# A change to a kernel

A Trainium2 kernel in raw Bass. Each change is traced through the code before it is run; then its result is given, and at the end why.

## The inputs

From the reference program:

~~~python
D_MODEL = 1024
BATCH = 1
SEQ = 2048
DEPTH = 1
DEC_BATCH = 8
DEC_SEQ = 4
PAST_LEN = 2048
PAGE_SIZE = 128
W_GROUP = D_MODEL // 4
D_MIX = 4 * W_GROUP
N_HEADS = 4
HEAD_DIM = W_GROUP // N_HEADS
N_IN_COLS = 9 * W_GROUP
CONV_A = 4
CONV_B = 3
RGLRU_C = 8.0
POOL_WINDOWS = (2, 4, 8, 16)
POOL_BUF = max(POOL_WINDOWS) - 1
POOL_GROUP = W_GROUP // len(POOL_WINDOWS)
D_FF = 4 * D_MODEL
Q_BLOCK = 128
SB_BIAS_INIT = -7.0
ALPHA = (2.0 * DEPTH) ** 0.25
BETA = (8.0 * DEPTH) ** -0.25
LN_EPS = 1e-5
kernel_name = "hybrid_parallel_heads_decode_step"
~~~

The reference program's inputs, by name, type and shape:

~~~text
x_prompt: float32 [1, 2048, 1024]
x_sample: float32 [8, 4, 1024]
cache_k: float32 [1, 160, 128, 4, 64]
cache_v: float32 [1, 160, 128, 4, 64]
state_rglru_h: float32 [1, 8, 256]
state_conv_a: float32 [1, 8, 3, 256]
state_conv_b: float32 [1, 8, 2, 256]
state_pool: float32 [1, 8, 15, 256]
page_table: int32 [8, 16]
ln_in_g: float32 [1024]
ln_in_b: float32 [1024]
w_in: float32 [1, 1024, 2304]
conv_a_w: float32 [1, 4, 256]
conv_a_b: float32 [1, 256]
lru_wa: float32 [1, 4, 64, 64]
lru_ba: float32 [1, 256]
lru_wx: float32 [1, 4, 64, 64]
lru_bx: float32 [1, 256]
lru_lambda: float32 [1, 256]
conv_b_w: float32 [1, 3, 256]
sb_bias: float32 [1, 4]
pool_w: float32 [1, 4, 64, 64]
pool_scale: float32 [1, 256]
w_out: float32 [1, 1024, 1024]
ln1_g: float32 [1, 1024]
ln1_b: float32 [1, 1024]
w_ff1: float32 [1, 1024, 4096]
w_ff2: float32 [1, 4096, 1024]
ln2_g: float32 [1, 1024]
ln2_b: float32 [1, 1024]
~~~

## The kernel

This version passes the check below. Parts that the changes do not touch are left out, as marked.

~~~python
from contextlib import ExitStack, contextmanager
import numpy as np
import concourse.bass as bass
from concourse import mybir
F32 = mybir.dt.float32
F32R = mybir.dt.float32r
I32 = mybir.dt.int32
ACT = mybir.ActivationFunctionType
ALU = mybir.AluOpType
P = 128
D = 1024
KT = D // P
SEQ = 2048
DECB, DECT = 8, 4
SMP = DECB * DECT
TOK = SEQ + SMP
BLK = 416
NB = TOK // BLK
ROW = 104
# ... lines 20 to 26 stand in the diff
NPG = 16
PAST = NPG * PAGE
QT = SEQ // P
CHW = 512
ALPHA = 2.0 ** 0.25
EPS = 1e-5
# ... lines 33 to 36 left out
ORDER = [(g, c) for g in (XA, GA, XB, GC, GB, XP, K, V, Q) for c in (0, 1)]
AT = {gc: n for n, gc in enumerate(ORDER)}
K0 = AT[K, 0]
PCW, PCB, PBA, PBX, PLAM, PBW, PSC, PINV, NPV = 0, 4, 5, 6, 7, 8, 11, 12, 13
# ... lines 41 to 52 stand in the diff
    return sum(-(-(m % QT + 1) // 4) for m in range(n))
def build(nc, x_all, w_all, pvec, lnp, rows2, gates_a, gates_x, poolw, sbh, sbr, masks, ident_d, ck, cv, ptab,
          st_h, st_a, st_b, st_p, y_out, kv_out, so_out):
    ctx = ExitStack()
    with ctx:
        def sb(name, shape, dt=F32, stack=ctx):
            return stack.enter_context(nc.sbuf_tensor(name, shape, dt))
        def sem(name):
            return ctx.enter_context(nc.semaphore(name))
        proj_d = nc.dram_tensor("proj_scratch", (NC_IN, P, TOK), F32, kind="Internal").ap()
        x1_d = nc.dram_tensor("x1_scratch", (KT, P, TOK), F32, kind="Internal").ap()
        y_d = nc.dram_tensor("mixed_scratch", (KT, P, TOK), F32, kind="Internal").ap()
        vn_d = nc.dram_tensor("vnew_scratch", (SMP, 2 * P), F32, kind="Internal").ap()
        PS = ctx.enter_context(nc.psum_tensor("PS", [P, 8, 512], F32))
        ident = sb("ident", [P, P])
        raw = sb("w_raw", [P, 2, KT * P])
        wh = sb("w_hi", [P, 2, KT * P], F32R)
        wl = sb("w_lo", [P, 2, KT * P], F32R)
        pv = sb("pv", [P, 2, NPV])
        ln_gb = sb("ln_gb", [P, 4, KT])
# ... lines 73 to 76 left out
        bn = sb("bn", [P, 4, 2, 6])
        mv = sb("mv", [P, 4, 2])
        var = sb("var", [P, 4])
        std = sb("std", [P, 4])
        rstd = sb("rstd", [P, 4])
        nmr = sb("nmr", [P, 4])
# ... lines 83 to 85 left out
        with ExitStack() as e1:
            xh = sb("x_hi", [P, KT, TOK], F32R, e1)
            xl = sb("x_lo", [P, KT, TOK], F32R, e1)
            with ExitStack() as e:
                xin = sb("xin", [P, NR, D], F32, e)
                nat1 = sb("nat1", [P, NR, D], F32, e)
# ... lines 92 to 111 left out
        with ExitStack() as e:
# ... lines 113 to 115 left out
            vN = sb("vN", [P, QT, P], F32, e)
            sP = sb("sP", [P, 2, SEQ], F32, e)
            nP = sb("nP", [P, 2, SEQ], F32, e)
            pP = sb("pP", [P, SEQ + 1], F32, e)
# ... lines 120 to 136 stand in the diff
        s_xin, s_t1st = sem("xin_in"), sem("x1_stored")
        s_ve, s_std, s_nmr = sem("var_made"), sem("std_made"), sem("nmr_made")
        s_nat = sem("tile_normalised")
        s_bt = sem("back_transposed")
        s_xh, s_xf, s_xl = sem("x_hi_made"), sem("x_full_made"), sem("x_lo_made")
# ... lines 142 to 166 left out
        s_yin, s_x1in = sem("y_in"), sem("x1_in")
        s_yh, s_yl = sem("y_hi_made"), sem("y_lo_made")
        s_step, s_oev, s_ft = sem("step_done"), sem("outproj_evacuated"), sem("forward_transposed")
        s_r, s_hh, s_hf, s_hl = sem("relu_made"), sem("h_hi_made"), sem("h_full_made"), sem("h_lo_made")
        s_fev = sem("mlp_evacuated")
        s_row, s_out, s_so = sem("row_scaled"), sem("y_stored"), sem("state_stored")
        s_rowfree = sem("nat3_free")
        def wait_apart(eng, sem, value):
            eng.wait_ge(sem, value)
            eng.nop(nofuse=True)
# ... lines 177 to 179 left out
            def up(self, ins):
                ins.then_inc(self.sem, 1)
                self.n += 1
            def sync(self):
                wait_apart(self.eng, self.sem, self.base + self.n)
            def op(self, ins):
                self.up(ins)
                self.sync()
            @contextmanager
            def loop(self, count, per):
                base, n = self.base, self.n
                with self.eng.Fori(0, count) as i:
                    self.base, self.n = base + n + i * per, 0
                    yield i
                    assert self.n == per, (self.n, per)
                self.base, self.n = base, n + count * per
        block = ctx.enter_context(nc.Block())
        @block.sync
        def _(sp):
# ... lines 199 to 202 left out
            def load_raw(slot, tile):
                sp.dma_start(raw[:, slot, :], w_all[bass.ds(tile, 1)].rearrange("o p n -> p (o n)")).then_inc(
                    s_raw[slot], 16)
# ... lines 206 to 281 left out
            with sp.Fori(0, DECB) as b:
                sp.wait_ge(s_vnuse, b + 1)
                sp.dma_start(vnew[:, :], vn_d[bass.ds(b * DECT, DECT)]).then_inc(s_vnin, 16)
                for c in range(4):
# ... lines 286 to 288 left out
                    for g in range(4):
                        sp.dma_start(vpg[:, c % 2, g, :], cv[bass.ds(ids[g], 1)].rearrange("o p n -> p (o n)")).then_inc(
                            s_vin[c % 2], 16)
            sp.wait_ge(s_yse, 4)
            for c in range(2):
                sp.dma_start(y_d[4 + c, :, SEQ:TOK], ycs[:, c, :]).then_inc(s_yst, 16)
# ... lines 295 to 298 left out
            with sp.Fori(0, 2) as hp:
                sp.wait_ge(s_pair, hp + 1)
                sp.dma_start(qT[:, :], proj_d[bass.ds(hp + AT[Q, 0], 1), :, 0:SEQ].rearrange("o p t -> p (o t)")).then_inc(s_qkv, 16)
                sp.dma_start(kT[:, :], kv_out[bass.ds(hp, 1), :, 0:SEQ].rearrange("o p t -> p (o t)")).then_inc(s_qkv, 16)
                sp.dma_start(vT[:, :], kv_out[bass.ds(hp + 2, 1), :, 0:SEQ].rearrange("o p t -> p (o t)")).then_inc(s_qkv, 16)
                sp.wait_ge(s_yc, hp * 32 + 32)
                sp.dma_start(y_d[bass.ds(hp + 4, 1), :, 0:SEQ].rearrange("o p t -> p (o t)"), ycT[:, :]).then_inc(s_ycs, 16)
# ... lines 306 to 325 stand in the diff
                        ins = pe.transpose(PS[:, 4 + k % 4, j * ROW:(j + 1) * ROW], nat[0:ROW, j, k * P:(k + 1) * P],
                                           ident[0:ROW, 0:ROW])
                    ins.then_inc(s_bt, 1)
            def step(slot, out, moving, first, last):
                for k in range(KT):
                    mh, ml = moving(k)
                    w_h, w_l = wh[:, slot, k * P:(k + 1) * P], wl[:, slot, k * P:(k + 1) * P]
                    pe.matmul(out, w_h, mh, start=(first and k == 0), stop=False)
                    pe.matmul(out, w_h, ml, start=False, stop=False)
                    ins = pe.matmul(out, w_l, mh, start=False, stop=(last and k == KT - 1))
                return ins
# ... lines 337 to 343 stand in the diff
                for u in range(2):
                    pe.wait_ge(s_wh, i * 2 + (u + 1))
                    pe.wait_ge(s_wl, i * 2 + (u + 1))
                    for b in range(NB):
                        pe.wait_ge(s_ev1, i * 10 + (5 * u + b + 1))
                        cols = slice(b * BLK, (b + 1) * BLK)
                        step(u, PS[:, b, 0:BLK], lambda k: (xh[:, k, cols], xl[:, k, cols]), True, True).then_inc(s_grp, 1)
            pe.wait_ge(s_const, CONST_ALL)
            pe.wait_ge(s_ev1, NB * NC_IN + NB)
            n = 0
            for c in range(2):
                for what in range(3):
                    pe.wait_ge(s_xc, 2 * c + (1 if what < 2 else 2))
                    src = mx[2] if what < 2 else mx[5]
                    for a in range(0, TOK, CHW):
# ... lines 359 to 361 left out
                        pe.matmul(PS[:, n % 4, 0:w], gsel[:, c, what, :], src[:, a:a + w], start=True, stop=True).then_inc(s_gps, 1)
# ... lines 363 to 367 left out
            for c in range(2):
                pe.transpose(PS[0:SMP, 6 + c, 0:P], kqs[:, 4 + c, :], ident[:, :]).then_inc(s_vnt, 1)
# ... lines 370 to 373 left out
            for b in range(DECB):
                for h in range(2):
                    ins = pe.matmul(PS[:, 5, 0:DECT], qsel(b, h), kqs[:, 2 + h, b * DECT:(b + 1) * DECT],
                                    start=(b == 0 and h == 0), stop=(b == DECB - 1 and h == 1))
            ins.then_inc(s_zn, 1)
            with pe.Fori(0, NPG // 4) as c:
                for b in range(DECB + 1):
                    if b < DECB:
                        pe.wait_ge(s_kin[b % 2], c * (64 * DECB // 2) + 64 * (b // 2 + 1))
                        pe.wait_ge(s_kte, c * DECB + (b + 1))
                        for h in range(2):
                            for g in range(4):
                                ins = pe.transpose(PS[:, 2 * (b % 2) + h, g * P:(g + 1) * P],
# ... lines 387 to 423 left out
            with pe.Fori(0, 2) as hp:
                pe.wait_ge(s_qkv, hp * 48 + 48)
                for g in range(4):
                    for j in range(4):
                        t = 4 * g + j
                        ins = pe.transpose(PS[:, 4 + g, j * P:(j + 1) * P], vT[:, t * P:(t + 1) * P], ident[:, :])
# ... lines 430 to 445 left out
                for n in range(2 * QT):
# ... lines 447 to 452 left out
                    groups = [list(range(a, min(a + 4, qt + 1))) for a in range(0, qt + 1, 4)]
                    def values(g, at):
                        pe.wait_ge(s_wt, hp * 80 + (at + 1))
                        for j, t in enumerate(groups[g]):
                            ins = pe.matmul(PS[HD * hl_:HD * hl_ + HD, 6 + n % 2, 0:P], vN[:, t, HD * hl_:HD * hl_ + HD],
                                            wtP[:, at % 2, j * P:(j + 1) * P], start=(t == 0), stop=(t == qt))
                        ins.then_inc(s_av, 1)
                    for g, ts in enumerate(groups):
                        if tg >= 2:
                            pe.wait_ge(s_wt, hp * 80 + (tg - 1))
                        for j, t in enumerate(ts):
                            ins = pe.transpose(PS[:, 4 + tg % 2, j * P:(j + 1) * P], sP[:, n % 2, t * P:(t + 1) * P], ident[:, :])
                        ins.then_inc(s_tr, 1)
                        if g:
                            values(g - 1, tg - 1)
                        tg += 1
# ... lines 469 to 518 stand in the diff
            def split_hi(slot, uses):
                act.wait_ge(s_raw[slot], uses * 16)
# ... lines 521 to 528 stand in the diff
            split_hi(0, 1)
            split_hi(1, 1)
            with act.Fori(0, NB) as b:
                act.wait_ge(s_ve, b + 1)
                act.activation(std[0:ROW, :], var[0:ROW, :], ACT.Sqrt).then_inc(s_std, 1)
                act.wait_ge(s_nmr, b + 1)
                for j in range(NR):
                    norm(xin[0:ROW, j, :], nat1[0:ROW, j, :], j, j)
                back_hi(b, 0, t1, lambda k: xh[:, k, bass.ds(b * BLK, BLK)])
                act.wait_ge(s_xf, b * KT + KT)
                act.dma_start(x1_d[:, :, bass.ds(b * BLK, BLK)].rearrange("k p t -> p k t"), t1[:, :, :]).then_inc(s_t1st, 16)
            act.sem_inc(s_ev1, 5)
            act.sem_inc(s_stg[0], 16)
            act.sem_inc(s_stg[1], 16)
            act.wait_ge(s_t1st, 16 * NB + 16)
            with act.Fori(0, NC_IN // 2) as i:
                for u in range(2):
                    act.wait_ge(s_stg[u], i * 16 + 16)
                    for b in range(NB):
                        act.wait_ge(s_grp, i * 10 + (5 * u + b + 1))
                        act.activation(stage[:, u, b * BLK:(b + 1) * BLK], PS[:, b, 0:BLK], ACT.Copy).then_inc(s_ev1, 1)
# ... lines 550 to 601 left out
            with act.Fori(0, 2) as hp:
# ... lines 603 to 606 left out
                def sig(n):
# ... lines 608 to 612 left out
                    for a in range(0, W, CHW):
# ... lines 614 to 617 left out
                        act.activation(nP[:, n % 2, a:a + w], PS[:, cc % 4, 0:w], ACT.Sigmoid, scale=-HD ** -0.5,
                                       bias=nbias_h[:, bass.ds(hp * 2 + hl_, 1)]).then_inc(s_sn, 1)
                        cc += 1
                sig(0)
                for n in range(2 * QT):
# ... lines 623 to 625 left out
                    for a in range(0, qt + 1, 4):
# ... lines 627 to 630 left out
                        act.activation(wtP[:, tg % 2, 0:w], PS[:, 4 + tg % 2, 0:w], ACT.Copy).then_inc(s_wt, 1)
                        tg += 1
            act.wait_ge(s_pair, 3)
            act.wait_ge(s_ycs, 48)
            act.wait_ge(s_yst, 32)
            for m in s_mst:
# ... lines 637 to 682 stand in the diff
            def split_lo(slot, n_hi):
                dve.wait_ge(s_wh, n_hi)
                dve.tensor_tensor(wl[:, slot, :], raw[:, slot, :], wh[:, slot, :].bitcast(F32), ALU.subtract).then_inc(s_wl, 1)
            def moments(srcs, width, seq):
                for j, src in enumerate(srcs):
                    for h in range(2):
                        ins = dve.bn_stats(bn[0:ROW, j, h, :], src[:, h * 512:(h + 1) * 512])
                own.up(ins)
                own.sync()
                for j in range(width):
                    ins = dve.bn_aggr(mv[0:ROW, j, :], bn[0:ROW, j, :, :])
                own.up(ins)
                own.sync()
                dve.tensor_scalar(var[0:ROW, 0:width], mv[0:ROW, 0:width, 1], EPS, None, ALU.add).then_inc(s_ve, 1)
                dve.wait_ge(s_std, seq + 1)
                own.up(dve.reciprocal(rstd[0:ROW, 0:width], std[0:ROW, 0:width]))
# ... lines 699 to 712 stand in the diff
            dve.memset(gsel[:, :, :, :], 0.0).then_inc(s_mzero, 1)
            dve.sem_inc(s_t1st, 16)
            dve.wait_ge(s_const, 32)
            split_lo(0, 1)
            split_lo(1, 2)
            with own.loop(NB, 3) as b:
                dve.wait_ge(s_xin, b * 16 + 16)
                moments([xin[0:ROW, j, :] for j in range(NR)], NR, b)
                dve.wait_ge(s_t1st, b * 16 + 16)
                cols = bass.ds(b * BLK, BLK)
                back_lo(b, 0, lambda k: t1[:, k, :], lambda k: xh[:, k, cols], lambda k: xl[:, k, cols], 0)
            with dve.Fori(0, NC_IN // 2) as i:
                for u in range(2):
                    dve.wait_ge(s_grp, i * 10 + (5 * u + 5))
                    split_lo(u, i * 2 + (u + 3))
            def op(ins):
                own.up(ins)
                own.sync()
# ... lines 731 to 838 left out
            for h in range(NH):
                rows = slice(HD * (h % 2), HD * (h % 2) + HD)
                a = (h // 2) * P + h * DECT
                dst = qbd[rows, a:a + DECB * 272].rearrange("p (b s) -> p b s", s=272)[:, :, 0:DECT]
# ... lines 843 to 853 left out
            for h in range(NH):
                rows = slice(HD * (h % 2), HD * (h % 2) + HD)
                src = PS[rows, 6 + h // 2, 0:DECB * 8].rearrange("p (b s) -> p b s", s=8)[:, :, DECT * (h % 2):DECT * (h % 2) + DECT]
# ... lines 857 to 861 left out
            dve.sem_inc(s_ycs, 16)
            dve.sem_inc(s_w, 1)
            with dve.Fori(0, 2) as hp:
# ... lines 865 to 871 left out
                for n in range(2 * QT):
# ... lines 873 to 875 left out
                    dve.tensor_tensor_scan(rev(pP[:, SEQ - W:SEQ]), rev(nP[:, n % 2, 0:W]), rev(nP[:, n % 2, 0:W]), 1.0,
                                           ALU.mult, ALU.bypass).then_inc(s_scan, 1)
                    dve.wait_ge(s_scan, hp * 32 + (n + 1))
                    dve.tensor_tensor(sP[:, n % 2, 0:W], sP[:, n % 2, 0:W], pP[:, SEQ - W + 1:SEQ + 1], ALU.mult).then_inc(s_w, 1)
                    if n >= 1:
                        result(n - 1)
                result(2 * QT - 1)
# ... lines 883 to 930 stand in the diff
            with pool.Fori(0, 2) as hp:
                for n in range(2 * QT):
                    W = (n % QT + 1) * P
                    wait_apart(pool, s_sn, hp * 80 + groups_until(n + 1))
                    for t, fill in ((sP, 0.0), (nP, 1.0)):
                        diag = t[:, n % 2, W - P:W]
                        ins = pool.affine_select(out=diag, in_=diag, compare_op=ALU.is_gt, fill=fill, base=0,
# ... lines 938 to 954 stand in the diff
def _channels(a):
    a = np.moveaxis(a, -1, 0)
    return np.ascontiguousarray(a.reshape((2, P) + a.shape[1:]))
def kernel(**inputs):
    import concourse.bacc as bacc
# ... lines 960 to 966 stand in the diff
    pvec = np.concatenate(per_channel, 1).reshape(2, P, NPV).transpose(1, 0, 2)
    lnp = np.stack([f[k].reshape(KT, P) for k in ("ln_in_g", "ln_in_b", "ln1_g", "ln1_b")]).transpose(2, 0, 1)
    rows2 = np.broadcast_to(np.stack([f["ln2_g"][0], f["ln2_b"][0]]), (P, 2, D))
    masks = np.zeros((P, DECT + 32), np.float32)
    masks[:, :DECT] = np.arange(DECT)[None] < (np.arange(P) % DECT)[:, None]
    for c in range(2):
        w = np.repeat(WINDOWS[2 * c:2 * c + 2], HD)[:, None]
        masks[:, DECT + 16 * c:DECT + 16 * c + 16] = 1.0 / np.minimum(w, np.arange(16)[None] + 1)
    n_pool = f["cache_k"].shape[1]
    arrays = {
        "x_all": np.concatenate([f["x_prompt"].reshape(SEQ, D), f["x_sample"].reshape(SMP, D)]),
        "w_all": w_all, "pvec": pvec, "lnp": lnp, "rows2": rows2,
        "gates_a": f["lru_wa"][0], "gates_x": f["lru_wx"][0], "poolw": f["pool_w"][0],
        "sbh": np.broadcast_to(f["sb_bias"][0], (P, NH)),
        "sbr": np.tile(np.repeat(f["sb_bias"][0], DECT), DECB)[:, None],
# ... lines 982 to 1010 left out
~~~

## The check

Each version is built for the chip and then run in the instruction-level simulator with its race detector on. The run must end, and the outputs must be finite and agree with the reference within bounds. A version can fail by a data race, a semaphore race, a deadlock, NaN or inf, wrong values, a read of memory that it has not written, or a refusal by the build. The simulator fills memory that was never written with NaN and refuses most reads of bytes that still belong to an earlier tile.

## Change 1, to the kernel above

~~~diff
--- before.py
+++ after.py
@@ -20,7 +20,19 @@
 NR = BLK // ROW
 NC_IN = 18
 FT = 32
-STEPS = KT + FT + KT * (FT // KT)
+HF = FT // 2
+NN = 8
+D1 = 4
+PRO = KT + NN
+SA_, SB_ = 0, HF - NN
+SC_ = SB_ + HF
+SD_ = SC_ + HF
+SE_ = SD_ + D1
+SD2 = SE_ + KT
+SN_ = SD2 + HF - D1
+STEPS = SN_ + NN
+LAST = STEPS - KT - NN
+TOTAL = PRO + (NB - 1) * STEPS + LAST
 HD = 64
 NH = 4
 PAGE = 128
@@ -41,12 +53,15 @@
 SO_H, SO_A, SO_B, SO_P = 0, 1 + DECB, 1 + DECB + BUFA * (1 + DECB), 1 + DECB + (BUFA + BUFB) * (1 + DECB)
 SO_N = (1 + DECB) * (1 + BUFA + BUFB + BUFP)
 NAT0 = NR
+NATB = NAT0 + NR * NB
 CONST_ALL = 16 * 18
 def ext_of(tile, halo):
     a = SEQ + halo
     return tile[:, a:a + DECB * (halo + DECT)].rearrange("p (b t) -> p b t", b=DECB)
 def new_of(tile):
     return tile[:, SEQ:TOK].rearrange("p (b t) -> p b t", b=DECB)
+def tile_of(t, k):
+    return t[:, bass.ds(k, 1), :].rearrange("p o t -> p (o t)")
 def rev(ap):
     return ap[:, ::-1]
 def groups_until(n):
@@ -120,17 +135,17 @@
             wtP = sb("wtP", [P, 2, CHW], F32, e)
             ycT = sb("ycT", [P, SEQ], F32, e)
         with ExitStack() as e:
-            hh = sb("h_hi", [P, FT, BLK], F32R, e)
-            hl = sb("h_lo", [P, FT, BLK], F32R, e)
+            hh = sb("h_hi", [P, HF, BLK], F32R, e)
+            hl = sb("h_lo", [P, HF, BLK], F32R, e)
             ah = sb("a_hi", [P, KT, BLK], F32R, e)
             al = sb("a_lo", [P, KT, BLK], F32R, e)
-            t3 = sb("t3", [P, KT, BLK], F32, e)
-            nat3 = sb("nat3", [P, NR * D], F32, e)
+            xr = sb("x_residual", [P, KT, BLK], F32, e)
+            acc = sb("mlp_sum", [P, KT, BLK], F32, e)
+            nat3 = sb("nat3", [P, NR, D], F32, e)
+            yin = sb("y_block", [P, KT, BLK], F32, e)
             rbuf = sb("rbuf", [P, 2, BLK], F32, e)
             hf = sb("hf", [P, BLK], F32, e)
             gb2 = sb("gb2", [P, 2, D], F32, e)
-        nat3t = nat3[:, :].rearrange("p (j d) -> p j d", j=NR)
-        yin = nat3[:, 0:KT * BLK].rearrange("p (k t) -> p k t", k=KT)
         s_const = sem("const_in")
         s_raw = [sem("raw_in0"), sem("raw_in1")]
         s_wh, s_wl = sem("w_hi_made"), sem("w_lo_made")
@@ -306,20 +321,26 @@
             sp.wait_ge(s_pair, 3)
             sp.wait_ge(s_ycs, 48)
             const(gb2[:, :, :], rows2)
-            with sp.Fori(0, NB) as b:
-                with sp.Fori(0, (STEPS - 2) // 2) as i:
+            def load_step(n, tile, u):
+                sp.wait_ge(s_wl, n + (NC_IN - 1))
+                load_raw(u, tile)
+            W0 = NC_IN + PRO
+            with sp.Fori(1, PRO // 2) as i:
+                for u in range(2):
+                    load_step(i * 2 + u, i * 2 + (NC_IN + u), u)
+            with sp.Fori(0, NB - 1) as b:
+                with sp.Fori(0, STEPS // 2) as i:
                     for u in range(2):
-                        sp.wait_ge(s_wl, b * STEPS + i * 2 + (NC_IN + u + 1))
-                        load_raw(u, i * 2 + (NC_IN + 2 + u))
-                for u in range(2):
-                    sp.wait_ge(s_wl, b * STEPS + (NC_IN + STEPS - 2 + u + 1))
-                    load_raw(u, NC_IN + u)
+                        load_step(b * STEPS + i * 2 + (PRO + u), i * 2 + (W0 + u), u)
+            for first, count, skip in ((0, SE_, 0), (SE_, LAST - SE_, KT)):
+                with sp.Fori(0, count // 2) as i:
+                    for u in range(2):
+                        load_step(i * 2 + (PRO + (NB - 1) * STEPS + first + u), i * 2 + (W0 + first + skip + u), u)
             sp.wait_ge(s_out, 16 * NR * NB)
         @block.tensor
         def _(pe):
-            def back(b, base):
-                nat = nat1 if base == 0 else nat3t
-                for k in range(KT):
+            def back(b, base, nat, ks=range(KT)):
+                for k in ks:
                     if k >= 4:
                         pe.wait_ge(s_xf, b * KT + (base + k - 3))
                     for j in range(NR):
@@ -337,7 +358,7 @@
             pe.wait_ge(s_const, 32)
             with pe.Fori(0, NB) as b:
                 pe.wait_ge(s_nat, b * NR + (NAT0 + NR))
-                back(b, 0)
+                back(b, 0, nat1)
             pe.wait_ge(s_xh, NB * KT)
             pe.wait_ge(s_xl, NB * KT)
             with pe.Fori(0, NC_IN // 2) as i:
@@ -469,50 +490,114 @@
                     values(len(groups) - 1, tg - 1)
                 pe.wait_ge(s_yc, hp * 32 + 32)
                 pe.sem_inc(s_pair, 1)
-            with pe.Fori(0, NB) as b:
-                pe.wait_ge(s_yh, b * 2 + 2)
-                pe.wait_ge(s_yl, b * 2 + 2)
+            def weights(n):
+                pe.wait_ge(s_wh, n + (NC_IN + 1))
+                pe.wait_ge(s_wl, n + (NC_IN + 1))
+            a_parts = lambda k: (ah[:, k, :], al[:, k, :])
+            def out_proj(n, blk, before_first):
+                pe.wait_ge(s_yh, blk * 2 + 2)
+                pe.wait_ge(s_yl, blk * 2 + 2)
                 for s in range(KT):
-                    pe.wait_ge(s_wh, b * STEPS + (NC_IN + s + 1))
-                    pe.wait_ge(s_wl, b * STEPS + (NC_IN + s + 1))
-                    if s >= 4:
-                        pe.wait_ge(s_oev, b * KT + (s - 3))
-                    step(s % 2, PS[:, s % 4, 0:BLK], lambda k: (ah[:, k, :], al[:, k, :]), True, True).then_inc(s_step, 1)
-                def forward(pair, done):
-                    pe.wait_ge(s_nat, done)
-                    for jj in range(2):
-                        j = 2 * pair + jj
-                        for k in range(KT):
-                            ins = pe.transpose(PS[0:ROW, 4 + 2 * jj + k // 4, (k % 4) * P:(k % 4 + 1) * P],
-                                               t3[:, k, j * ROW:(j + 1) * ROW], ident[:, :])
-                    ins.then_inc(s_ft, 1)
-                pe.wait_ge(s_oev, b * KT + KT)
-                for pair in range(2):
-                    forward(pair, b * 8 + (NAT0 + NR * NB + 2 * pair))
-                pe.wait_ge(s_nat, b * 8 + (NAT0 + NR * NB + 4))
-                back(b, NB * KT)
-                pe.wait_ge(s_xh, b * KT + (NB * KT + KT))
-                wait_apart(pe, s_xl, b * KT + (NB * KT + KT))
-                with pe.Fori(0, FT // 4) as i:
+                    weights(n + s)
+                    if s < 4:
+                        before_first(s)
+                    else:
+                        pe.wait_ge(s_oev, blk * KT + (s - 3))
+                    step(s % 2, PS[:, s % 4, 0:BLK], a_parts, True, True).then_inc(s_step, 1)
+            def ffn1(n, f, u):
+                weights(n)
+                pe.wait_ge(s_r, f + 1)
+                step(u % 2, PS[:, u % 4, 0:BLK], a_parts, True, True).then_inc(s_step, 1)
+            def ffn2(n, o, h, u, free, before=lambda q: None):
+                for q in range(2):
+                    before(q)
+                    weights(n + q)
+                    pe.wait_ge(s_hh, h + KT * (q + 1))
+                    pe.wait_ge(s_hl, h + (KT * (q + 1) + 1))
+                    if q == 0:
+                        pe.wait_ge(s_fev, o + 1)
+                        free()
+                    step(q, PS[:, u % 4, 0:BLK], lambda k: (hh[:, KT * q + k, :], hl[:, KT * q + k, :]),
+                         q == 0, q == 1).then_inc(s_step, 1)
+            def forward(src, lnb, j):
+                pe.wait_ge(s_nat, lnb + (NATB + j - 1))
+                for k in range(KT):
+                    bank = 4 + 2 * (j % 2) + k // 4
+                    ins = pe.transpose(PS[0:ROW, bank, (k % 4) * P:(k % 4 + 1) * P], src[:, k, j * ROW:(j + 1) * ROW], ident[:, :])
+                ins.then_inc(s_ft, 1)
+            def back1(blk, lnb, q):
+                if q == 0:
+                    pe.wait_ge(s_nat, lnb + (NATB + NR))
+                back(blk, NB * KT, nat3, range(2 * q, 2 * q + 2))
+            def split_x1(blk):
+                pe.wait_ge(s_xh, blk * KT + (NB * KT + KT))
+                wait_apart(pe, s_xl, blk * KT + (NB * KT + KT))
+            def ffn_body(b, n):
+                with pe.Fori(0, (HF - NN) // 4) as i:
                     for u in range(4):
-                        pe.wait_ge(s_wh, b * STEPS + i * 4 + (NC_IN + KT + u + 1))
-                        pe.wait_ge(s_wl, b * STEPS + i * 4 + (NC_IN + KT + u + 1))
-                        pe.wait_ge(s_r, b * FT + i * 4 + (u + 1))
-                        step(u % 2, PS[:, u, 0:BLK], lambda k: (ah[:, k, :], al[:, k, :]), True, True).then_inc(s_step, 1)
-                pe.wait_ge(s_hh, b * FT + FT)
-                wait_apart(pe, s_hl, b * FT + (FT + 1))
-                with pe.Fori(0, KT // 2) as i:
-                    for u in range(2):
-                        pe.wait_ge(s_fev, b * KT + i * 2 + (u + 1))
-                        for q in range(4):
-                            s = 4 * u + q
-                            pe.wait_ge(s_wh, b * STEPS + i * 8 + (NC_IN + KT + FT + s + 1))
-                            pe.wait_ge(s_wl, b * STEPS + i * 8 + (NC_IN + KT + FT + s + 1))
-                            step(s % 2, PS[:, u, 0:BLK], lambda k: (hh[:, 8 * q + k, :], hl[:, 8 * q + k, :]),
-                                 q == 0, q == 3).then_inc(s_step, 1)
-                pe.wait_ge(s_fev, b * KT + (KT + 2))
-                for pair in range(2):
-                    forward(pair, b * 8 + (NAT0 + NR * NB + 4 + 2 * pair))
+                        ffn1(n + i * 4 + u, b * FT + i * 4 + (NN + u), u)
+                with pe.Fori(0, 2) as i:
+                    for u in range(4):
+                        ffn2(n + i * 8 + (SB_ + 2 * u), b * (2 * KT) + i * 4 + u, b * FT, u,
+                             lambda: pe.wait_ge(s_r, b * FT + (HF + u + 1)))
+                with pe.Fori(0, HF // 4) as i:
+                    for u in range(4):
+                        pe.wait_ge(s_fev, b * (2 * KT) + (KT + u + 1))
+                        ffn1(n + i * 4 + (SC_ + u), b * FT + i * 4 + (HF + u), u)
+            def iteration_tail(b, n):
+                ln1, ln2 = b * 8 + 4, b * 8 + 8
+                def output(o, free, before=lambda q: None):
+                    at = SD_ if o < D1 // 2 else SD2 - D1
+                    ffn2(n + (at + 2 * o), b * (2 * KT) + (KT + o), b * FT + HF, o, free, before)
+                for o in range(D1 // 2):
+                    output(o, lambda: pe.wait_ge(s_r, b * FT + (FT + o + 1)))
+                def bank_free(s):
+                    if s < D1 // 2:
+                        pe.wait_ge(s_fev, b * (2 * KT) + (KT + s + 5))
+                    else:
+                        pe.wait_ge(s_r, b * FT + (FT + s + 1))
+                out_proj(n + SE_, b + 1, bank_free)
+                def norm1(d):
+                    if d == 1:
+                        pe.wait_ge(s_oev, b * KT + 2 * KT)
+                    if 1 <= d <= NR:
+                        forward(xr, ln1, d - 1)
+                    if 6 <= d < 10:
+                        back1(b + 1, ln1, d - 6)
+                for o in range(D1 // 2, KT):
+                    output(o, lambda: pe.wait_ge(s_oev, b * KT + (KT + min(o + 5, KT))),
+                           lambda q: norm1(2 * o - D1 + q))
+                split_x1(b + 1)
+                for a in range(NN):
+                    if a == 1:
+                        pe.wait_ge(s_fev, b * (2 * KT) + (2 * KT + 4))
+                    if 1 <= a <= NR:
+                        forward(acc, ln2, a - 1)
+                    if a < 4:
+                        pe.wait_ge(s_fev, b * (2 * KT) + (KT + a + 9))
+                    ffn1(n + (SN_ + a), b * FT + (FT + a), a)
+            out_proj(0, 0, lambda s: None)
+            pe.wait_ge(s_oev, KT)
+            for j in range(NR):
+                forward(xr, 0, j)
+            for q in range(4):
+                back1(0, 0, q)
+            split_x1(0)
+            for a in range(NN):
+                ffn1(KT + a, a, a)
+            with pe.Fori(0, NB - 1) as b:
+                n = b * STEPS + PRO
+                ffn_body(b, n)
+                iteration_tail(b, n)
+            b, n = NB - 1, (NB - 1) * STEPS + PRO
+            ffn_body(b, n)
+            with pe.Fori(0, 2) as i:
+                for u in range(4):
+                    ffn2(n + (SD_ + 2 * u) + i * 8, b * (2 * KT) + KT + u + i * 4, b * FT + HF, u,
+                         lambda: pe.wait_ge(s_r, b * FT + (FT + u + 1)))
+            pe.wait_ge(s_fev, NB * 2 * KT + 4)
+            for j in range(NR):
+                forward(acc, 8 * b + 4, j)
         @block.scalar
         def _(act):
             own = Tally(act, s_act)
@@ -521,8 +606,8 @@
                 act.activation(wh[:, slot, :], raw[:, slot, :], ACT.Copy).then_inc(s_wh, 1)
             def norm(src, dst, j, col):
                 act.activation(dst, src, ACT.Identity, bias=nmr[0:ROW, col:col + 1], scale=rstd[0:ROW, col:col + 1]).then_inc(s_nat, 1)
-            def back_hi(b, base, full, hi):
-                for k in range(KT):
+            def back_hi(b, base, full, hi, ks=range(KT)):
+                for k in ks:
                     wait_apart(act, s_xf, b * KT + (base + k + 1))
                     act.activation(hi(k), full[:, k, :], ACT.Copy).then_inc(s_xh, 1)
             act.wait_ge(s_const, 32)
@@ -637,46 +722,99 @@
                 act.wait_ge(m, 32)
             act.sem_inc(s_r, 4)
             act.sem_inc(s_rowfree, 1)
-            act.sem_inc(s_ft, 1)
-            with act.Fori(0, NB) as b:
-                def hi_after(s, off):
-                    act.wait_ge(s_step, b * STEPS + s + (off + 1))
-                    slot = off % 2
-                    act.wait_ge(s_raw[slot], b * (STEPS * 8) + s * 8 + (NC_IN * 8 + 16 + (off - slot) * 8 + 16))
-                    act.activation(wh[:, slot, :], raw[:, slot, :], ACT.Copy).then_inc(s_wh, 1)
-                act.wait_ge(s_rowfree, b + 1)
-                act.wait_ge(s_ft, b * 4 + 1)
-                cols = bass.ds(b * BLK, BLK)
-                act.dma_start(yin, y_d[:, :, cols].rearrange("k p t -> p k t")).then_inc(s_yin, 16)
-                act.dma_start(t3[:, :, :], x1_d[:, :, cols].rearrange("k p t -> p k t")).then_inc(s_x1in, 16)
-                act.wait_ge(s_yin, b * 16 + 16)
+            def hi_after(n, u):
+                act.wait_ge(s_step, n + 1)
+                act.wait_ge(s_raw[u], n * 8 + (NC_IN + 4 - u) * 8)
+                act.activation(wh[:, u, :], raw[:, u, :], ACT.Copy).then_inc(s_wh, 1)
+            def cols(blk):
+                return bass.ds(blk * BLK, BLK)
+            def load_y(blk):
+                act.dma_start(yin[:, :, :], y_d[:, :, cols(blk)].rearrange("k p t -> p k t")).then_inc(s_yin, 16)
+            def load_x1(blk):
+                act.dma_start(xr[:, :, :], x1_d[:, :, cols(blk)].rearrange("k p t -> p k t")).then_inc(s_x1in, 16)
+            def split_y(blk):
+                act.wait_ge(s_yin, blk * 16 + 16)
                 for g in range(2):
                     act.activation(ah[:, 4 * g:4 * g + 4, :], yin[:, 4 * g:4 * g + 4, :], ACT.Copy).then_inc(s_yh, 1)
-                for s in range(KT):
-                    hi_after(0, s)
-                def ln_scale(seq, dsts):
-                    for pair in range(2):
-                        act.wait_ge(s_ve, b * 4 + (NB + seq + pair + 1))
-                        act.activation(std[0:ROW, 0:2], var[0:ROW, 0:2], ACT.Sqrt).then_inc(s_std, 1)
-                        act.wait_ge(s_nmr, b * 4 + (NB + seq + pair + 1))
-                        for jj in range(2):
-                            j = 2 * pair + jj
-                            norm(PS[0:ROW, 4 + 2 * jj:6 + 2 * jj, :].rearrange("p a b -> p (a b)"), nat3t[0:ROW, j, :], j, jj)
+            def ln_std(lnb, j):
+                act.wait_ge(s_ve, lnb + (NB + j + 1))
+                act.activation(std[0:ROW, j:j + 1], var[0:ROW, j:j + 1], ACT.Sqrt).then_inc(s_std, 1)
+            def ln_norm(lnb, j):
+                act.wait_ge(s_nmr, lnb + (NB + j + 1))
+                bank = 4 + 2 * (j % 2)
+                norm(PS[0:ROW, bank:bank + 2, :].rearrange("p a b -> p (a b)"), nat3[0:ROW, j, :], j, j)
+            def hidden_hi(f, at, u):
+                act.wait_ge(s_hf, f + 1)
+                act.activation(rbuf[:, u % 2, :], PS[:, u % 4, 0:BLK], ACT.Relu).then_inc(s_r, 1)
+                wait_apart(act, s_r, f + 5)
+                act.activation(tile_of(hh, at), rbuf[:, u % 2, :], ACT.Square).then_inc(s_hh, 1)
+            def back_hi1(blk, q):
+                back_hi(blk, NB * KT, xr, lambda k: ah[:, k, :], range(2 * q, 2 * q + 2))
+            def norm1_task(blk, lnb, d):
+                if 0 < d <= NR:
+                    ln_norm(lnb, d - 1)
+                if d < NR:
+                    ln_std(lnb, d)
+                if 5 <= d < 9:
+                    back_hi1(blk, d - 5)
+            load_y(0)
+            load_x1(0)
+            split_y(0)
+            for s in range(KT):
+                hi_after(s, s % 2)
+            for d in range(9):
+                norm1_task(0, 0, d)
+            for a in range(NN):
+                hi_after(KT + a, a % 2)
+                hidden_hi(a, a, a)
+            def ffn_body(b, n):
+                with act.Fori(0, (HF - NN) // 4) as i:
+                    for u in range(4):
+                        hi_after(n + i * 4 + u, u % 2)
+                        hidden_hi(b * FT + i * 4 + (NN + u), i * 4 + (NN + u), u)
+                with act.Fori(0, HF // 4) as i:
+                    for u in range(4):
+                        hi_after(n + i * 4 + (SB_ + u), u % 2)
+                yield
+                with act.Fori(0, HF // 4) as i:
+                    for u in range(4):
+                        hi_after(n + i * 4 + (SC_ + u), u % 2)
+                        hidden_hi(b * FT + i * 4 + (HF + u), i * 4 + u, u)
+            with act.Fori(0, NB - 1) as b:
+                n = b * STEPS + PRO
                 act.wait_ge(s_yl, b * 2 + 2)
-                ln_scale(0, None)
-                back_hi(b, NB * KT, t3, lambda k: ah[:, k, :])
-                with act.Fori(0, FT // 4) as i:
-                    for u in range(4):
-                        hi_after(i * 4, KT + u)
-                        act.wait_ge(s_hf, b * FT + i * 4 + (u + 1))
-                        act.activation(rbuf[:, u % 2, :], PS[:, u, 0:BLK], ACT.Relu).then_inc(s_r, 1)
-                        wait_apart(act, s_r, b * FT + i * 4 + (u + 5))
-                        act.activation(hh[:, bass.ds(i * 4 + u, 1), :].rearrange("p o t -> p (o t)"), rbuf[:, u % 2, :],
-                                       ACT.Square).then_inc(s_hh, 1)
-                with act.Fori(0, KT // 2) as i:
-                    for s in range(8):
-                        hi_after(i * 8, KT + FT + s)
-                ln_scale(2, None)
+                load_y(b + 1)
+                part = ffn_body(b, n)
+                next(part)
+                act.wait_ge(s_fev, b * (2 * KT) + (KT + 4))
+                load_x1(b + 1)
+                next(part, None)
+                split_y(b + 1)
+                for s in range(SD_, SD2):
+                    hi_after(n + s, s % 2)
+                for d in range(SN_ - SD2):
+                    hi_after(n + (SD2 + d), d % 2)
+                    if d == 1:
+                        act.wait_ge(s_rowfree, b + 1)
+                    norm1_task(b + 1, b * 8 + 4, d)
+                for a in range(NN):
+                    hi_after(n + (SN_ + a), a % 2)
+                    hidden_hi(b * FT + (FT + a), a, a)
+                    if 0 < a <= NR:
+                        ln_norm(b * 8 + 8, a - 1)
+                    if a < NR:
+                        ln_std(b * 8 + 8, a)
+            b, n = NB - 1, (NB - 1) * STEPS + PRO
+            for _ in ffn_body(b, n):
+                pass
+            with act.Fori(0, (HF - 2) // 2) as i:
+                for u in range(2):
+                    hi_after(n + i * 2 + (SD_ + u), u)
+            for j in range(NR + 1):
+                if j:
+                    ln_norm(b * 8 + 4, j - 1)
+                if j < NR:
+                    ln_std(b * 8 + 4, j)
         @block.vector
         def _(dve):
             own = Tally(dve, s_dve)
@@ -699,14 +837,16 @@
                 own.sync()
                 dve.scalar_tensor_tensor(out=nmr[0:ROW, 0:width], in0=mv[0:ROW, 0:width, 0], scalar=-1.0,
                                          in1=rstd[0:ROW, 0:width], op0=ALU.mult, op1=ALU.mult).then_inc(s_nmr, 1)
-            def back_lo(b, base, full, hi, lo, which):
-                for n in range(KT + 1):
-                    if n < KT:
-                        dve.wait_ge(s_bt, b * KT + (base + n + 1))
-                        dve.tensor_scalar(full(n), PS[:, 4 + n % 4, 0:BLK], ln_gb[:, which, n:n + 1], ln_gb[:, which + 1, n:n + 1],
+            def back_lo(b, base, full, hi, lo, which, ks=range(KT)):
+                ks = list(ks)
+                for n in range(len(ks) + 1):
+                    if n < len(ks):
+                        k = ks[n]
+                        dve.wait_ge(s_bt, b * KT + (base + k + 1))
+                        dve.tensor_scalar(full(k), PS[:, 4 + k % 4, 0:BLK], ln_gb[:, which, k:k + 1], ln_gb[:, which + 1, k:k + 1],
                                           ALU.mult, ALU.add).then_inc(s_xf, 1)
                     if n:
-                        k = n - 1
+                        k = ks[n - 1]
                         dve.wait_ge(s_xf, b * KT + (base + k + 1))
                         dve.wait_ge(s_xh, b * KT + (base + k + 1))
                         dve.tensor_tensor(lo(k), full(k), hi(k).bitcast(F32), ALU.subtract).then_inc(s_xl, 1)
@@ -883,48 +1023,115 @@
             dve.wait_ge(s_pair, 3)
             dve.wait_ge(s_ycs, 48)
             dve.sem_inc(s_hf, 2)
-            dve.sem_inc(s_fev, 2)
+            dve.sem_inc(s_fev, 4)
             dve.sem_inc(s_hl, 1)
-            with own.loop(NB, 12) as b:
-                def lo_after(s, off):
-                    dve.wait_ge(s_step, b * STEPS + s + (off + 1))
-                    split_lo(off % 2, b * STEPS + s + (NC_IN + off + 3))
-                dve.wait_ge(s_yin, b * 16 + 16)
+            def lo_after(n, u):
+                dve.wait_ge(s_step, n + 1)
+                split_lo(u, n + (NC_IN + 3))
+            def split_y(blk):
+                dve.wait_ge(s_yin, blk * 16 + 16)
                 for g in range(2):
-                    dve.wait_ge(s_yh, b * 2 + (g + 1))
+                    dve.wait_ge(s_yh, blk * 2 + (g + 1))
                     dve.tensor_tensor(al[:, 4 * g:4 * g + 4, :], yin[:, 4 * g:4 * g + 4, :], ah[:, 4 * g:4 * g + 4, :].bitcast(F32),
                                       ALU.subtract).then_inc(s_yl, 1)
-                dve.wait_ge(s_x1in, b * 16 + 16)
+            def out_proj(n, blk):
+                dve.wait_ge(s_x1in, blk * 16 + 16)
                 for s in range(KT):
-                    lo_after(0, s)
-                    dve.scalar_tensor_tensor(out=t3[:, s, :], in0=t3[:, s, :], scalar=ALPHA, in1=PS[:, s % 4, 0:BLK],
+                    lo_after(n + s, s % 2)
+                    dve.scalar_tensor_tensor(out=xr[:, s, :], in0=xr[:, s, :], scalar=ALPHA, in1=PS[:, s % 4, 0:BLK],
                                              op0=ALU.mult, op1=ALU.add).then_inc(s_oev, 1)
-                def ln_moments(seq):
-                    for pair in range(2):
-                        dve.wait_ge(s_ft, b * 4 + (seq + pair + 2))
-                        moments([PS[0:ROW, 4 + 2 * jj:6 + 2 * jj, :].rearrange("p a b -> p (a b)") for jj in range(2)], 2,
-                                b * 4 + (NB + seq + pair))
-                ln_moments(0)
-                back_lo(b, NB * KT, lambda k: t3[:, k, :], lambda k: ah[:, k, :], lambda k: al[:, k, :], 2)
-                with dve.Fori(0, FT // 4) as i:
+            def hidden_lo(f, at, u):
+                dve.wait_ge(s_r, f + 5)
+                dve.wait_ge(s_hl, f + 1)
+                dve.tensor_tensor(hf[:, :], rbuf[:, u % 2, :], rbuf[:, u % 2, :], ALU.mult).then_inc(s_hf, 1)
+                dve.wait_ge(s_hf, f + 3)
+                dve.wait_ge(s_hh, f + 1)
+                dve.tensor_tensor(tile_of(hl, at), hf[:, :], tile_of(hh, at).bitcast(F32), ALU.subtract).then_inc(s_hl, 1)
+            def ln_var(lnb, j):
+                dve.wait_ge(s_ft, lnb + (j + 1))
+                bank = 4 + 2 * (j % 2)
+                for h in range(2):
+                    ins = dve.bn_stats(bn[0:ROW, j, h, :], PS[0:ROW, bank + h, :])
+                own.up(ins)
+                own.sync()
+                own.up(dve.bn_aggr(mv[0:ROW, j, :], bn[0:ROW, j, :, :]))
+                own.sync()
+                dve.tensor_scalar(var[0:ROW, j:j + 1], mv[0:ROW, j, 1:2], EPS, None, ALU.add).then_inc(s_ve, 1)
+            def ln_nmr(lnb, j):
+                dve.wait_ge(s_std, lnb + (NB + j + 1))
+                own.up(dve.reciprocal(rstd[0:ROW, j:j + 1], std[0:ROW, j:j + 1]))
+                own.sync()
+                dve.scalar_tensor_tensor(out=nmr[0:ROW, j:j + 1], in0=mv[0:ROW, j, 0:1], scalar=-1.0,
+                                         in1=rstd[0:ROW, j:j + 1], op0=ALU.mult, op1=ALU.mult).then_inc(s_nmr, 1)
+            def norm_task(lnb, d):
+                if 0 < d <= NR:
+                    ln_nmr(lnb, d - 1)
+                if d < NR:
+                    ln_var(lnb, d)
+            def back_task(blk, d):
+                if 5 <= d < 9:
+                    back_lo(blk, NB * KT, lambda k: xr[:, k, :], lambda k: ah[:, k, :], lambda k: al[:, k, :], 2,
+                            range(2 * d - 10, 2 * d - 8))
+            def output(o, u, half):
+                dst, ps = tile_of(acc, o), PS[:, u % 4, 0:BLK]
+                if half == 0:
+                    dve.scalar_tensor_tensor(out=dst, in0=tile_of(xr, o), scalar=ALPHA, in1=ps, op0=ALU.mult,
+                                             op1=ALU.add).then_inc(s_fev, 1)
+                else:
+                    dve.tensor_tensor(dst, dst, ps, ALU.add).then_inc(s_fev, 1)
+            def ffn_body(b, n):
+                with dve.Fori(0, (HF - NN) // 4) as i:
                     for u in range(4):
-                        lo_after(i * 4, KT + u)
-                        dve.wait_ge(s_r, b * FT + i * 4 + (u + 5))
-                        dve.wait_ge(s_hl, b * FT + i * 4 + (u + 1))
-                        dve.tensor_tensor(hf[:, :], rbuf[:, u % 2, :], rbuf[:, u % 2, :], ALU.mult).then_inc(s_hf, 1)
-                        dve.wait_ge(s_hf, b * FT + i * 4 + (u + 3))
-                        dve.wait_ge(s_hh, b * FT + i * 4 + (u + 1))
-                        f = bass.ds(i * 4 + u, 1)
-                        dve.tensor_tensor(hl[:, f, :].rearrange("p o t -> p (o t)"), hf[:, :],
-                                          hh[:, f, :].rearrange("p o t -> p (o t)").bitcast(F32), ALU.subtract).then_inc(s_hl, 1)
-                with dve.Fori(0, KT // 2) as i:
-                    for u in range(2):
-                        for q in range(4):
-                            lo_after(i * 8, KT + FT + 4 * u + q)
-                        tk = t3[:, bass.ds(i * 2 + u, 1), :].rearrange("p o t -> p (o t)")
-                        dve.scalar_tensor_tensor(out=tk, in0=tk, scalar=ALPHA, in1=PS[:, u, 0:BLK],
-                                                 op0=ALU.mult, op1=ALU.add).then_inc(s_fev, 1)
-                ln_moments(2)
+                        lo_after(n + i * 4 + u, u % 2)
+                        hidden_lo(b * FT + i * 4 + (NN + u), i * 4 + (NN + u), u)
+                with dve.Fori(0, 2) as i:
+                    for u in range(4):
+                        for q in range(2):
+                            lo_after(n + i * 8 + (SB_ + 2 * u + q), q)
+                        output(i * 4 + u, u, 0)
+                with dve.Fori(0, HF // 4) as i:
+                    for u in range(4):
+                        lo_after(n + i * 4 + (SC_ + u), u % 2)
+                        hidden_lo(b * FT + i * 4 + (HF + u), i * 4 + u, u)
+                dve.wait_ge(s_fev, b * (2 * KT) + (KT + 4))
+            split_y(0)
+            out_proj(0, 0)
+            for d in range(9):
+                norm_task(0, d)
+                back_task(0, d)
+            for a in range(NN):
+                lo_after(KT + a, a % 2)
+                hidden_lo(a, a, a)
+            with own.loop(NB - 1, 24) as b:
+                n = b * STEPS + PRO
+                ffn_body(b, n)
+                split_y(b + 1)
+                for s in range(D1):
+                    lo_after(n + (SD_ + s), s % 2)
+                    if s % 2:
+                        output(s // 2, s // 2, 1)
+                out_proj(n + SE_, b + 1)
+                for d in range(SN_ - SD2):
+                    lo_after(n + (SD2 + d), d % 2)
+                    if d % 2:
+                        output((D1 + d) // 2, (D1 + d) // 2, 1)
+                    norm_task(b * 8 + 4, d)
+                    back_task(b + 1, d)
+                for a in range(NN):
+                    lo_after(n + (SN_ + a), a % 2)
+                    hidden_lo(b * FT + (FT + a), a, a)
+                    norm_task(b * 8 + 8, a)
+            b, n = NB - 1, (NB - 1) * STEPS + PRO
+            ffn_body(b, n)
+            for o in range(KT):
+                if o < KT - 1:
+                    for q in range(2):
+                        lo_after(n + (SD_ + 2 * o + q), q)
+                else:
+                    dve.wait_ge(s_step, TOTAL)
+                output(o, o, 1)
+            for d in range(NR + 1):
+                norm_task(b * 8 + 4, d)
         @block.gpsimd
         def _(pool):
             own = Tally(pool, s_pool)
@@ -938,17 +1145,19 @@
                                                  pattern=[[-1, P]], channel_multiplier=1)
                     ins.then_inc(s_msk, 1)
             pool.wait_ge(s_const, CONST_ALL + 16)
-            with own.loop(NB, NR) as b:
+            def store_rows(b, lnb):
                 for j in range(NR):
-                    pool.wait_ge(s_nat, b * 8 + (NAT0 + NR * NB + 4 + j + 1))
-                    row = nat3t[0:ROW, j, :]
-                    own.up(pool.tensor_tensor(row, row, gb2[0:ROW, 0, :], ALU.mult))
-                    own.sync()
+                    pool.wait_ge(s_nat, lnb + (NATB + j + 1))
+                    row = nat3[0:ROW, j, :]
+                    own.op(pool.tensor_tensor(row, row, gb2[0:ROW, 0, :], ALU.mult))
                     pool.tensor_tensor(row, row, gb2[0:ROW, 1, :], ALU.add).then_inc(s_row, 1)
                     pool.wait_ge(s_row, b * NR + (j + 1))
                     pool.dma_start(y_out[bass.ds(b * BLK + j * ROW, ROW)], row).then_inc(s_out, 16)
                 pool.wait_ge(s_out, b * (16 * NR) + 16 * NR)
                 pool.sem_inc(s_rowfree, 1)
+            with own.loop(NB - 1, NR) as b:
+                store_rows(b, b * 8 + 8)
+            store_rows(NB - 1, (NB - 1) * 8 + 4)
 def _tiles(w, rows, cols):
     a = w.reshape(rows, KT, P, cols, P)
     return a.transpose(3, 0, 2, 1, 4).reshape(cols * rows, P, KT * P)
@@ -960,7 +1169,11 @@
     from concourse.bass_utils import run_bass_kernel_spmd
     f = {k: np.asarray(v) for k, v in inputs.items()}
     w_in = _tiles(f["w_in"][0], 1, NC_IN)[[2 * g + c for g, c in ORDER]]
-    w_all = np.concatenate([w_in, _tiles(f["w_out"][0], 1, KT), _tiles(f["w_ff1"][0], 1, FT), _tiles(f["w_ff2"][0], 4, KT)])
+    w_o, w_1 = _tiles(f["w_out"][0], 1, KT), _tiles(f["w_ff1"][0], 1, FT)
+    w_2 = _tiles(f["w_ff2"][0], 4, KT).reshape(KT, 4, P, KT * P)
+    w_2 = [w_2[:, 2 * h:2 * h + 2].reshape(HF, P, KT * P) for h in range(2)]
+    iteration = [w_1[NN:HF], w_2[0], w_1[HF:], w_2[1][:D1], w_o, w_2[1][D1:], w_1[:NN]]
+    w_all = np.concatenate([w_in, w_o, w_1[:NN]] + iteration)
     per_channel = [f["conv_a_w"][0].T, f["conv_a_b"][0][:, None], f["lru_ba"][0][:, None], f["lru_bx"][0][:, None],
                    f["lru_lambda"][0][:, None], f["conv_b_w"][0].T, f["pool_scale"][0][:, None],
                    np.repeat(np.float32(1.0) / np.array(WINDOWS, np.float32), HD)[:, None]]
~~~

### Trace

1. The diff in order.
   - Constants: HF=16, NN=8, D1=4, PRO=16, SB_=8, SC_=24, SD_=40, SE_=44, SD2=52, SN_=64, STEPS=72, LAST=56, TOTAL=360; NATB=24; `tile_of`.
   - Buffers: `hh`/`hl` are halved; `t3` becomes `xr` and `acc`; `nat3` is 3-D; `yin` has its own bytes.
   - SP: weight loads go through `load_step`.
   - PE: a prologue, four overlapped iterations and a last part; banks 0-3 for products, 4-7 for transposes.
   - ACT: the same schedule; the `s_ft` seed is gone and the `s_rowfree` wait has moved.
   - DVE: per-row layer norm, outputs in two halves, `own.loop(NB - 1, 24)`, `s_fev` seed 4.
   - Pool: `store_rows`, looped four times plus once.
   - Host: the order of `w_all`.

2. Space. The old stage held 176000 bytes per partition. The new one holds 53248+26624+26624+16384+13312+3328+1664+8192 = 149376. It shrinks, so no space refusal. `gb2` moves down, and SP loads it after `sp.wait_ge(s_pair, 3)` and `s_ycs`. The attention buffers are finished by then. Whether an older mixer store still reads those bytes depends on omitted lines.

3. Weight order. `iteration` holds 8+16+16+4+8+12+8 = 72 tiles, after 18+16. SP loads n=2..15 from tiles 20..33, then n=16.. from tile 34. In the last block the first 44 tiles run from 34, then 12 from 34+44+8=86, which is `w_2[1][4:]` at offset 52. n ends at 359. `load_step` waits for `s_wl` ≥ n+17, the low split of step n-2. `_tiles` with rows=4 is output-major, so half h gives quarters 2h and 2h+1 per output, matching `hh[:, KT * q + k, :]`. This closes.

4. Weight handshake. `hi_after(n,u)` waits for `s_raw[u]` at 8n+(22-u)*8: n=0 gives 176 = 11 loads, and n=1 gives 8+168 = 176. Step n+2 is the 11th load of its slot, so this agrees. PE waits for n+19, and the split for step n+2 makes count n+21. The last calls reach n=304+53=357 on ACT and DVE, serving step 359. The counts close.

5. Are banks 0-3 free before each product?
   - First-half outputs wait for `s_r` ≥ 32b+17+u, which is relu 12+u with seed 4, and `s_fev` ≥ o+1, output o-4.
   - The SC_ steps wait for 16b+9+u, output 4+u.
   - `bank_free(0)` waits for 16b+13, second-half output 0; s=2 waits for 32b+35, relu 30, bank 2.
   - Output o=2 waits for `s_oev` at 8b+15, projection s=6 in bank 2.
   - `ffn1` at SN_ waits for 16b+17+a, output 4+a.
   
   Each names the last reader of its bank. Closed.

6. Can half-size `hh` be overwritten while it is read? Second-half tile 0 is written after `hi_after(n + SC_)`, so s_step ≥ n+25. The first-half products end at n+23, and the Trainium skill's TensorE page says matmuls complete in program order. Next-block tiles follow step n+64, after all second-half products. `ffn2` waits for `s_hh` at h+8 and h+16 and `s_hl` one higher (seed 1). Closed.

7. `ah`, `xr`, `acc`, `yin`. `split_y(b + 1)` follows step n+39, the last ffn1. `load_x1(b+1)` waits for `s_fev` at 16b+12, all eight first-half outputs, the last readers of `xr`. The DVE's own wait for 16b+12 covers the later read of `acc`. PE's `forward(acc, ...)` waits for 16b+20, all sixteen. `load_y(b+1)` waits for `s_yl` at 2b+2. No fault here.

8. Layer norm counts. Order: LN1(0) at base 0, LN1(b+1) at 8b+4, LN2(b) at 8b+8, last LN2(4) at 36. `forward` j waits for lnb+24+j-1, norm j-2 in the same two banks. `s_ve`, `s_std` and `s_nmr` each rise once per row from NB=5. The tally is 3 per row, 12 per norm, 24 per iteration, as the assertion demands. `mv`, `var` and the rest have one column per row.

9. Deadlock around norm 1? DVE at d=0 waits for `s_ft`, raised by the transposes PE issues before step SD2+1, whose weights were split at SD2-1. DVE at d=5 waits for `s_bt`, raised before step SD2+6, while step SD2+5 needs only the split of d=3. Row 3's norm, ACT d=4, precedes `back1` at d=6. LN2 has the same shape at SN_, and forward(acc) comes after outputs DVE has already reached. No cycle found.

10. `nat3` has three users: ACT norms write it, PE `back1` reads it, and Pool rewrites rows in place and stores them by DMA. Does every ACT write follow the previous store?
    - Pool ends each block with `pool.wait_ge(s_out, ...)` and `pool.sem_inc(s_rowfree, 1)`. With ACT's seed 1, `store_rows` for block b leaves s_rowfree = b+2.
    - ACT waits `act.wait_ge(s_rowfree, b + 1)` at d==1 inside `act.Fori(0, NB - 1)`. b=0 needs 1. b=1 needs 2, block 0 stored. b=3 needs 4, block 2 stored.
    - Within an iteration, LN2(b) overwrites what `back1` read. PE issued that before step n+64, and ACT waits for that step. Fine.

11. The last write. At the end of iteration b=3, ACT writes LN2(3) into `nat3`, and Pool starts `store_rows(3)`, which ends with s_rowfree = 5. ACT then runs `ffn_body(4, ...)`, the `hi_after` loop, and `ln_norm(b * 8 + 4, j - 1)`, writing `nat3[0:ROW, j, :]` for LN2(4). The waits on that path are `s_step`, `s_raw`, `s_hf`, `s_r`, `s_ve` and `s_nmr`. None of them requires 5 on s_rowfree.

12. Could another engine carry the order? PE's last part waits on `s_wh`, `s_wl`, `s_r`, `s_hh`, `s_hl`, `s_fev` and `s_nat`. DVE waits on `s_step`, `s_wh`, `s_r`, `s_hl`, `s_hf`, `s_hh`, `s_fev`, `s_ft`, `s_std` and its own tally. SP's loads wait on `s_wl`, and its wait on `s_out` comes after all of them. In `store_rows(3)` Pool raises only its tally, `s_row`, `s_rowfree`, and `s_out` by its DMA; none of these leads to ACT's final norms. So Pool's two multiplies/adds on row j and the DMA reading it are unordered with ACT's next write of row j. The removed loop waited `s_rowfree` ≥ b+1 for b=4 too, which was 5. The Trainium skill's DMA page says only the full completion count shows a DMA done, and here ACT never waits for it.

13. Weighing. About 56 weight steps lie between store and overwrite, so in time the values would probably be right, yet no edge orders them. A race detector that follows semaphore order should report `nat3` in every run. No earlier-met fault was found in the weight order, banks, counts or deadlock checks. The `gb2` placement stays a small unseen risk of the same class. Forecast: a data race between the block-3 row store on Pool and the final normalisation on ACT.

Verdict before the run: it fails with a data race (chance of passing: 8 in 100).

### Result

The version failed with a data race.

~~~text
RaceCondition: Single-core race (core 0)
WRITE(nat3) without proper synchronization with prior op READ(nat3) that updates y_stored to 208, but this WRITE only waited on y_stored >= 192. The prior op is SDMA packets on SWDGE queue 0 (qPoolDynamic) engines 0,1,2,3,4,5,6,7,8,9,10,11,12,13,14 (#12 on engine 0).
Prior Instruction I-11798 :  PL DMACopy out=[dt.float32@y_out_set:R[Pool_tmp_11796][[1024, 104], [1, 1024]], R64[Pool_bcreg1_lo:Pool_bcreg1_hi]] in=[dt.float32@nat3_set:[[4096, 104], [1, 1024]], R64[Pool_bcreg1_lo:Pool_bcreg1_hi]] queue=qPoolDynamic mode=Copy oob_is_err=True cce_op=AluOpType.bypass single_packet=False ant_dge_precooked=False  update:S[y_stored]+=16
Current Instruction I-9022 : ACT Activation wait:S[nmr_made]>=42 out=[dt.float32@nat3_set:[[4096, 104], [1, 1024]]] in=[dt.float32@PS_set+2048:[[4096, 104], [1, 1024]], dt.float32@nmr_set:[[4, 104], [1, 1]], dt.float32@rstd_set:[[4, 104], [1, 1]], 0] func=ActivationFunctionType.Identity  update:S[tile_normalised]++1
~~~

## Trying a fix

Step 11 names this fault: nmr_made >= 42 is 36 + NB + 1, the final norm's row 0, and y_stored 208 is store 13, block 3's first row. ACT's last s_rowfree wait, for 4, covers 192. The repair is a wait for NB before that norm.

~~~diff
--- before.py
+++ after.py
@@ -811,4 +811,5 @@
                 for u in range(2):
                     hi_after(n + i * 2 + (SD_ + u), u)
+            act.wait_ge(s_rowfree, NB)
             for j in range(NR + 1):
                 if j:
~~~

s_rowfree reaches 5 from the seed of 1 and four block stores, the last raised after Pool waits for y_stored 256. That orders every row of block 3 before the final norms. Pool needs only tile_normalised 60, which ACT has already raised, so no cycle arises; the sixth increment follows the norms. No buffer grows. The remaining risk is a hidden fault in the last norm or stores, and their printed counts agree: step 360, tile_normalised 64, y_stored 320. Chance of passing: 91 in 100.

The patched version passed the check.

The run confirms the added wait and shows no fault in the last norms and stores behind it; the patched version was not run on a chip. It cures the fault and keeps the schedule of the change. It gives up a little overlap: row 0's norm now waits for all four row stores, and the first `ln_std`, which does not touch `nat3`, waits too. The wait could also stand inside the row loop, just before `ln_norm` of row 0.

## Why change 1 failed

An engine's write must be ordered after the completion of an earlier DMA that reads the same bytes. The message applies this rule, and the Trainium skill's DMA page agrees that the completion semaphore is what orders a DMA's end. Before the change, the wait stood in a loop that ran for all `NB` blocks, the last included. On a chip the order is equally unenforced, but 56 weight steps lie between, so actual damage is unlikely; this was not run.

The trace in hindsight. The forecast was right. Steps 10 to 12 decided it, and they hold: values 4 and 5 of `s_rowfree`, the unguarded final norms, and the search for another path. Step 2 left the reuse of `gb2`'s bytes open because of omitted lines. The patched version leaves that placement alone and passes, so the simulator settles that doubt for its own check. Step 13's view that the values would probably be right stays not run. Step 12 also named Pool's multiply and add as unordered with the ACT write; the message names only the store, and the added wait covers all three.

To carry over. When the last trip of a loop is peeled off, list every wait in the old body, and check that each order it gave still holds in the peeled part, by a wait of its own or by another path. Here that order was the previous trip's DMA store before the rewrite of the buffer.
